# A change to a kernel

A Trainium2 kernel in raw Bass. Each change is traced through the code before it is run; then its result is given, and at the end why.

## The inputs

From the reference program:

~~~python
D_MODEL = 1024
BATCH = 1
SEQ = 256
DEPTH = 2
N_MIXERS = 2
N_A_LAYERS = (DEPTH + 1) // 2
N_B_LAYERS = DEPTH // 2
N_HEADS = 16
HEAD_DIM = 64
N_KV_HEADS = 4
GROUP = N_HEADS // N_KV_HEADS
IDX_HEADS = 8
IDX_DIM = 64
TOPK_MAX = 256
Q_BLOCK = 128
Q_W = N_HEADS * HEAD_DIM
KV_W = N_KV_HEADS * HEAD_DIM
IQ_W = IDX_HEADS * IDX_DIM
DSA_WIDTHS = (Q_W, KV_W, KV_W, IQ_W, IDX_DIM, IDX_HEADS)
DSA_IN = sum(DSA_WIDTHS)
DSA_SPLITS = tuple(int(s) for s in np.cumsum(DSA_WIDTHS)[:-1])
RWKV_HEAD = 64
RWKV_HEADS = D_MODEL // RWKV_HEAD
DECAY_LORA = 64
AAA_LORA = 64
GATE_LORA = 160
GN_EPS = 64e-5
D_FF = 2816
N_MOD = 9
RMS_EPS = 1e-6
kernel_name = "hybrid_dsa_rwkv7_macaron_adaln"
~~~

The reference program's inputs, by name, type and shape:

~~~text
x: float32 [1, 256, 1024]
c: float32 [1, 1024]
ada_w: float32 [2, 1024, 9216]
ada_b: float32 [2, 9216]
ffn_w_gu: float32 [2, 2, 1024, 5632]
ffn_w_down: float32 [2, 2, 2816, 1024]
dsa_w_in: float32 [1, 1024, 2120]
dsa_q_norm: float32 [1, 64]
dsa_k_norm: float32 [1, 64]
dsa_ik_norm: float32 [1, 64]
dsa_w_out: float32 [1, 1024, 1024]
rwkv_mu: float32 [1, 6, 1024]
rwkv_w_rkv: float32 [1, 3, 1024, 1024]
rwkv_w0: float32 [1, 1024]
rwkv_w1: float32 [1, 1024, 64]
rwkv_w2: float32 [1, 64, 1024]
rwkv_a0: float32 [1, 1024]
rwkv_a1: float32 [1, 1024, 64]
rwkv_a2: float32 [1, 64, 1024]
rwkv_g1: float32 [1, 1024, 160]
rwkv_g2: float32 [1, 160, 1024]
rwkv_k_k: float32 [1, 1024]
rwkv_k_a: float32 [1, 1024]
rwkv_r_k: float32 [1, 16, 64]
rwkv_ln_w: float32 [1, 1024]
rwkv_ln_b: float32 [1, 1024]
rwkv_w_out: float32 [1, 1024, 1024]
~~~

## The kernel

This version passes the check below. Parts that the changes do not touch are left out, as marked.

~~~python
from contextlib import ExitStack
import concourse.bass as bass
from concourse import mybir
P = 128
F32 = mybir.dt.float32
F32R = mybir.dt.float32r
BF16 = mybir.dt.bfloat16
ALU = mybir.AluOpType
ACT = mybir.ActivationFunctionType
AX = mybir.AxisListType
RMS_EPS = 1e-6
def trunk(nc, a, out):
    SEQ, D = a["x"].shape[1:]
    TT = SEQ // P
    KD = D // P
    FF = a["ffn_w_down"].shape[2]
    FB = 256
    NB = FF // FB
    HD = 64
    QH = a["dsa_w_out"].shape[1] // HD
    KVH = 4
# ... lines 22 to 24 left out
    CH = 32
    NC = SEQ // CH
    RH = a["rwkv_r_k"].shape[1]
    WA, GL = a["rwkv_w1"].shape[2], a["rwkv_g1"].shape[2]
# ... lines 29 to 33 left out
    HALF = 512
# ... lines 35 to 47 left out
    with ctx:
# ... lines 49 to 79 left out
        stat = place("stat", [P, 16])
# ... lines 81 to 135 left out
        mix_w = place("mix_w", [P, KD, SEQ], at=gu_at + 24 * K1)
        mix_a = place("mix_a", [P, KD, SEQ], at=gl_at + 24 * K1)
        mix_g = place("mix_g", [P, KD, SEQ], at=r0)
        mix_v = place("mix_v", [P, KD, SEQ], at=gu_at + 24 * K1)
        mix_r = place("mix_r", [P, KD, SEQ], at=gl_at + 24 * K1)
        mixes = [mix_k, mix_v, mix_r]
        hid_wa = place("hid_wa", [P, SEQ], at=r0 + 16 * K1)
        hid_g = place("hid_g", [P, 2, SEQ], at=r0 + 17 * K1)
        kk_junk = place("kk_junk", [P, 8, HD], BF16, at=r0 + 19 * K1)
        sigT = place("sigT", [P, KD, SEQ], at=dn_at + 32 * K1)
        aT = place("aT", [P, KD, SEQ], at=dn_at + 40 * K1)
# ... lines 147 to 150 left out
        decay_before, negT = sigT, sigT
        bT, kdT, rT = aT, gain, decay_in
# ... lines 153 to 155 left out
        v_tok = place("v_tok", [P, TT, D], at=r0)
        r_tok = place("r_tok", [P, TT, HALF], at=dn_at + 28 * K1)
        inv = place("inv", [P, TT, RH, CH], at=dn_at + 8 * K1)
        Aak = place("ak", [P, TT, RH, CH], at=dn_at + 12 * K1)
# ... lines 160 to 162 left out
        U = place("U", [P, TT, D], at=raw2_at)
        b_end = place("b_end", [P, KD, SEQ], at=gu_at + 24 * K1)
        g2 = place("g2", [P, 2, D], at=gl_at + 24 * K1)
        a_tok = place("a_tok", [P, TT, D], at=gu_at)
        b_tok = place("b_tok", [P, TT, D], at=dn_at + 32 * K1)
        kd_tok = place("kd_tok", [P, TT, D], at=gl_at + 8 * K1)
        rp = [place("rp_0", [P, RH, 2, CH], at=dn_at + 28 * K1), place("rp_1", [P, RH, 2, CH], at=dn_at + 12 * K1)]
# ... lines 170 to 175 left out
        y_tok = [place("y_tok_0", [P, D], at=dn_at + 8 * K1), place("y_tok_1", [P, D], at=dn_at + 16 * K1)]
        gn_sq = place("gn_sq", [P, D], at=dn_at + 20 * K1)
        S_part = place("S_part", [P, KD, HD], at=dn_at + 24 * K1)
        S = place("S", [P, KD, HD], at=r0 + 16 * K1)
# ... lines 180 to 188 left out
        bank = [ctx.enter_context(nc.psum_tensor(f"bank{i}", [P, HALF], F32)) for i in range(8)]
        acc = [[bank[0], bank[1]], [bank[2], bank[3]]]
        G = [bank[4], bank[5]]
        TB = [bank[6], bank[7]]
# ... lines 193 to 254 left out
        rwkv_in = sem("rwkv_in")
        lora1_in = sem("lora1_in")
        lora2_in = sem("lora2_in")
        uT_ready = sem("uT_ready")
        mix_ready = sem("mix_ready")
# ... lines 260 to 262 left out
        lora_ready = sem("lora_ready")
        wa_hid_ready = sem("wa_hid_ready")
        wa_ready = sem("wa_ready")
        wa_out = sem("wa_out")
# ... lines 267 to 272 left out
        tok_out = sem("tok_out")
        ba_ready = sem("ba_ready")
        ba_out = sem("ba_out")
        inv_saved = sem("inv_saved")
        inv_loaded = sem("inv_loaded")
        inv_made = sem("inv_made")
        inv_stored = sem("inv_stored")
        inv_back = [sem("inv_back_0"), sem("inv_back_1")]
        x1_ready = sem("x1_ready")
        x1_out = sem("x1_out")
        wt_ready = sem("wt_ready")
        wt_out = sem("wt_out")
# ... lines 285 to 288 left out
        ys_ready = sem("ys_ready")
# ... lines 290 to 297 left out
        b_end_ready = sem("b_end_ready")
# ... lines 299 to 307 left out
        m_split = sem("m_split")
# ... lines 309 to 322 left out
        GROUPS = [(0, "ik", None, 0), (1, "iq", 0, 0), (2, "iq", 1, 0), (3, "q", 0, 0), (6, "q", 0, 4), (7, "k", 0, 0),
# ... lines 324 to 326 left out
        K_BLOCK, V_BLOCK, R_BLOCK, RWKV_OUT0 = 40, 42, 44, 46
        SLOTS = ((0, 0), (0, 1), (1, 0))
        MIX_K, MIX_V, MIX_R = range(3)
        def slot_of(n, i):
            return SLOTS[(2 * (n - K_BLOCK) + i) % 3]
        inv_dram = [nc.dram_tensor(f"inverse_{i}", [TT * 4 * RH, CH * CH], F32, kind="Internal").ap() for i in range(2)]
        g_ready_rwkv = sem("g_ready_rwkv")
# ... lines 334 to 341 left out
        def run_blocks(eng, f, step):
            for first, count, loop in blocks_of(f):
# ... lines 344 to 347 left out
                else:
                    with eng.Fori(first, first + count - 1, 2) as b:
                        step(b, first % 2, first < nv)
                        step(b + 1, (first + 1) % 2, first < nv)
        def by_e(x, e):
# ... lines 353 to 358 stand in the diff
            x = a["x"].rearrange("b (t p) d -> p (b t) d", p=P)
# ... lines 360 to 442 left out
            def rwkv(q):
# ... lines 444 to 468 left out
                for name, dst in (("rwkv_w1", w1), ("rwkv_a1", a1)):
                    sp.dma_start(dst[:], a[name][0].rearrange("(k p) n -> p k n", p=P)).then_inc(lora1_in, 16)
                sp.wait_ge(uT_ready, 4)
                sp.dma_start(wa2[0:WA, :], a["rwkv_w2"][0]).then_inc(lora2_in, 16)
                sp.dma_start(wa2[WA:2 * WA, :], a["rwkv_a2"][0]).then_inc(lora2_in, 16)
                load_projection(V_BLOCK, w_v, 0)
                sp.wait_ge(lora_ready, 2)
# ... lines 476 to 491 stand in the diff
                sp.wait_ge(mix_split, 6)
                sp.dma_start(g2[:, 0, :], a["rwkv_g2"][0, 0:P, :]).then_inc(lora1_in, 16)
                sp.dma_start(g2[0:GL - P, 1, :], a["rwkv_g2"][0, P:GL, :]).then_inc(lora1_in, 16)
                load_projection(RWKV_OUT0, a["rwkv_w_out"][0], 0)
# ... lines 496 to 503 stand in the diff
            ffn(0)
# ... lines 505 to 557 left out
        def _(pe):
# ... lines 559 to 791 left out
            def rwkv(q):
                turn_tile(q, 1)
                pe.wait_ge(lora1_in, 3 * 16)
                pe.wait_ge(uT_ready, 4)
                hs = lambda hh: slice(hh * HD, (hh + 1) * HD)
                half_of = lambda e: slice(e * HD, (e + 1) * HD)
# ... lines 798 to 805 stand in the diff
                    rows = slice(e * WA, (e + 1) * WA)
                    for m in range(KD):
                        mm = nc.tensor.matmul(bank[m // 2][:, m % 2 * SEQ:(m % 2 + 1) * SEQ],
# ... lines 809 to 821 stand in the diff
                            mm = products(out[t][:], xT_hi[:, k, ts], xT_lo[:, k, ts], gu_hi[cols_of], gu_lo[cols_of],
                                          k == 0, k == KD - 1)
                        if i:
                            mm.then_inc(g_ready[t], 1)
                    if i == 0:
                        mm.then_inc(half_done, 1)
# ... lines 828 to 849 left out
                def ak():
                    pe.wait_ge(ba_out, 2)
                    pe.wait_ge(kd_ready, 2)
                    for j in range(KD):
                        for n in range(NC):
                            for e in range(2):
                                part = (half_of(e), j, chunk_of(n))
                                t, cc = divmod(n, 4)
                                mm = nc.tensor.matmul(bank[e][chunk_of(cc), (8 * t + j) * CH:(8 * t + j + 1) * CH],
                                                      kdT[part], negT[part], start=True, stop=True,
# ... lines 860 to 869 stand in the diff
                                                      skip_group_check=True, tile_position=(cc * CH, cc * CH))
                            yield j, e, mm
# ... lines 872 to 878 stand in the diff
                def turn_r(d):
                    into = G if d == 0 else bank[2:4]
                    pe.wait_ge(proj_out, 10 + 2 * d)
                    for t in range(TT):
                        for j in range(4):
# ... lines 884 to 899 stand in the diff
                        mm = nc.tensor.matmul(G[i][0:c1 - c0, 0:SEQ], g1[:, k, c0:c1], mix_g[:, k, :],
                                              start=k == 0, stop=k == KD - 1)
                    mm.then_inc(lora_ready, 1)
# ... lines 903 to 915 stand in the diff
# ... lines 916 to 919 left out
                pe.wait_ge(ba_out, 4)
# ... lines 921 to 923 left out
# ... lines 924 to 942 stand in the diff
                            for i, sta in enumerate((bT, kdT)):
                                for e in range(2):
                                    part = (half_of(e), j, chunk_of(4 * t + cc))
                                    mm = nc.tensor.matmul(into[e][chunk_of(cc), (2 * j + i) * CH:(2 * j + i + 1) * CH],
                                                          sta[part], rT[part], start=True, stop=True,
                                                          tile_position=(e * HD, cc * CH))
                                    if j == KD - 1 and cc == 3 and i:
                                        mm.then_inc(pairs_mm, 1)
# ... lines 951 to 966 stand in the diff
                    for hh in range(RH):
# ... lines 968 to 973 left out
                for c in range(NC - 1):
                    if c < 4:
                        pe.wait_ge(g_out, c + 1)
# ... lines 977 to 988 stand in the diff
# ... lines 989 to 994 left out
# ... lines 995 to 1015 stand in the diff
                    if c:
                        pe.wait_ge(s_ready, c)
                        for j in range(KD):
                            for e in range(2):
                                mm = nc.tensor.matmul(u0s[t][e][rows, j * HD:(j + 1) * HD], WT[half_of(e), j, ts],
                                                      S[half_of(e), j, :], start=False, stop=True, skip_group_check=True,
                                                      tile_position=(e * HD, cc * CH))
                                if j == KD - 1:
                                    mm.then_inc(u_mm, 1)
# ... lines 1025 to 1048 stand in the diff
                        for k in range(4):
                            mm = nc.tensor.transpose(into[d][:, k * P:(k + 1) * P],
# ... lines 1051 to 1057 stand in the diff
                front_products(j)
# ... lines 1059 to 1066 left out
        def _(act):
# ... lines 1068 to 1200 left out
            def rwkv(q):
                def round_half(n, i):
                    b = 2 * (n - K_BLOCK) + i
                    par, half = slot_of(n, i)
                    if b >= 3:
                        m, before = divmod(b - 3, 2)
                        if before:
                            act.wait_ge(g_ready[1], K_BLOCK + m + 1)
                        else:
                            act.wait_ge(half_done, m + 1)
                    act.wait_ge(raw_in[i], 32 * n + 32)
# ... lines 1212 to 1218 stand in the diff
                        ks = slice(4 * half, 4 * half + 4)
                        nc.scalar.copy(xT_hi[:, ks, :], mixes[m][:, ks, :]).then_inc(mix_hi_ready, 1)
                def projected(n, banks, dst):
                    for t in range(TT):
                        act.wait_ge(g_ready[t], n + 1)
                        nc.scalar.copy(dst(t), banks[t][:]).then_inc(proj_out, 1)
                def lora_hidden(i, dst, src, fn):
                    act.wait_ge(lora_ready, i + 1)
                    nc.scalar.activation(dst, src, fn).then_inc(wa_hid_ready, 1)
                def lora_sigmoid(e, dst):
                    for m in range(KD):
                        act.wait_ge(wa_ready, 4 * e + m // 2 + 1)
                        nc.scalar.activation(dst[:, m, :], bank[m // 2][:, m % 2 * SEQ:(m % 2 + 1) * SEQ],
                                             ACT.Sigmoid, bias=cols[:, e, m:m + 1]).then_inc(wa_out, 1)
                def kk_squares(d):
                    for t in range(TT):
                        act.wait_ge(kk_made, 2 * d + t + 1)
                        if d or t:
                            act.wait_ge(kk_squared, 16 * d + 8 * t)
                        for hh in range(8):
                            n = 32 + 16 * d + 8 * t + hh
                            nc.scalar.activation(kk_junk[:, hh, :], kk_toks[d][:, t, hh * HD:(hh + 1) * HD], ACT.Square,
                                                 accum_out=rstat[:, n:n + 1]).then_inc(kk_squared, 1)
                def kk_roots(d):
# ... lines 1243 to 1269 stand in the diff
                projected(K_BLOCK + 1, TB, lambda t: k_toks[1][:, t, :])
                round_mix(MIX_V)
                kk_squares(1)
# ... lines 1273 to 1278 stand in the diff
                projected(V_BLOCK + 1, bank[2:4], lambda t: v_tok[:, t, HALF:D])
# ... lines 1280 to 1291 left out
                x1_to_U(1, bank[0:2])
# ... lines 1293 to 1299 stand in the diff
                    nc.scalar.copy(dsts[what][:, t, d * HALF:(d + 1) * HALF], ring[i % 4][:]).then_inc(tok_out, 1)
                round_block(RWKV_OUT0, 1, free=True, halves=range(0, 1))
                for t in range(TT):
                    for d in range(2):
                        act.wait_ge(g_ready_rwkv, 2 * t + d + 1)
                        nc.scalar.copy(g_tok[:, t, d * HALF:(d + 1) * HALF], ring[2 * t + d][:]).then_inc(g_out, 1)
# ... lines 1306 to 1311 stand in the diff
                def wt_out_of(c, src):
                    act.wait_ge(wt_ready, c + 1)
                    nc.scalar.copy(WT[:, :, c * CH:(c + 1) * CH], src[:, 0:KD * CH].rearrange("p (j c) -> p j c", c=CH)
                                   ).then_inc(wt_out, 1)
                def m_out(i, src):
                    t, d = divmod(i, 2)
                    act.wait_ge(turned, 24 + i + 1)
                    nc.scalar.copy(xT_hi[:, 4 * d:4 * d + 4, t * P:(t + 1) * P], src[:].rearrange("p (k c) -> p k c", k=4)
                                   ).then_inc(m_hi, 1)
# ... lines 1321 to 1329 left out
                for c in range(NC):
                    t, cc = divmod(c, 4)
                    rows = chunk_rows(cc)
                    act.wait_ge(u_mm, 2 * c + 2)
# ... lines 1334 to 1350 stand in the diff
                    elif c == 6:
                        y_root(0)
                for i in range(2):
                    m_out(i, G[i])
# ... lines 1355 to 1361 stand in the diff
            def ffn(f, q):
# ... lines 1363 to 1446 left out
        def _(dve):
# ... lines 1448 to 1517 left out
            def rest_of_block(n, par, width=HALF, buf=raw, halves=range(2)):
                for i in halves:
                    ks = slice(4 * i, 4 * i + 4)
                    dve.wait_ge(hi_ready[i], n + 1)
                    nc.vector.tensor_tensor(gu_lo[:, par, ks, 0:width],
                                            buf[:, i, 0:4 * width].rearrange("p (k c) -> p k c", k=4),
                                            gu_hi[:, par, ks, 0:width].bitcast(F32), ALU.subtract).then_inc(split[i], 1)
# ... lines 1525 to 1582 left out
            def rwkv(q):
                def rest_half(n, i):
                    par, half = slot_of(n, i)
                    ks = slice(4 * half, 4 * half + 4)
                    dve.wait_ge(hi_ready[i], n + 1)
                    nc.vector.tensor_tensor(gu_lo[:, par, ks, :], raw[:, i, :].rearrange("p (k c) -> p k c", k=4),
                                            gu_hi[:, par, ks, :].bitcast(F32), ALU.subtract).then_inc(split[i], 1)
                dve.wait_ge(rwkv_in, 10 * 16)
                chain(nc.vector.memset(rk_heads[:], 0.0))
                for e in range(2):
                    rows = slice(e * HD, (e + 1) * HD)
                    nc.vector.tensor_copy(rk_heads[rows, :, e], cols[rows, 4, :]).then_inc(zeroed, 1)
# ... lines 1595 to 1599 left out
                nc.vector.tensor_tensor(xxT[:, :, 1:SEQ], uT[:, :, 0:SEQ - 1], uT[:, :, 1:SEQ], ALU.subtract
# ... lines 1601 to 1611 stand in the diff
                        dve.wait_ge(mix_hi_ready, 2 * m + half + 1)
                        nc.vector.tensor_tensor(xT_lo[:, ks, :], mixes[m][:, ks, :], xT_hi[:, ks, :].bitcast(F32),
                                                ALU.subtract).then_inc(mix_split, 1)
# ... lines 1615 to 1647 left out
                def ba_masked(d):
                    for e in range(2):
                        src = (bank[e], TB[e])[d]
                        dve.wait_ge(ba_ready, 2 * d + e + 1)
                        for t in range(TT):
                            dst = inv[:, t, :, :].rearrange("p (d j e) c -> p d j e c", d=2, e=2)[:, d, :, e, :]
                            ins = nc.vector.tensor_tensor(dst, src[:, t * P:(t + 1) * P].rearrange("p (j c) -> p j c", c=CH),
                                                          mask_of(0, 4), ALU.mult)
                        ins.then_inc(ba_out, 1)
# ... lines 1657 to 1671 left out
                def r_scaled(d):
                    for t in range(TT):
                        src = (G, bank[2:4])[d][t]
                        dve.wait_ge(turned, 8 + 2 * d + t + 1)
                        ins = nc.vector.tensor_tensor(part_of(rT, d, t), four(src), part_of(decay_in, d, t), ALU.mult)
                    ins.then_inc(r_ready, 1)
                def b_to_end():
                    per_chunk = lambda x: x[:].rearrange("p k (n c) -> p k n c", c=CH)
# ... lines 1680 to 1696 stand in the diff
                                             sigT[:].rearrange("p k c -> p (k c)"), 0.0, ALU.mult, ALU.add
# ... lines 1698 to 1709 stand in the diff
                chain(ins)
# ... lines 1711 to 1733 stand in the diff
                    tmp = inv_tmp[:, 0:n * n].rearrange("p (u s) -> p u s", u=n)
# ... lines 1735 to 1739 left out
                    else:
# ... lines 1741 to 1759 stand in the diff
                rp_masked(0)
# ... lines 1761 to 1767 left out
                def late_start():
                    dve.wait_ge(bonus_out, 1)
                    for t in range(TT):
                        ins = nc.vector.tensor_tensor(heads_of(late[:, t, :]), heads_of(v_tok[:, t, :]),
                                                      each_head(rstat_of(0, t)), ALU.mult)
                    chain(ins)
                def late_shift():
                    dve.wait_ge(ln_in, 3 * 16)
                    chain(nc.vector.tensor_tensor(late[:], late[:], ln[:, 1:2, :].broadcast_to([P, TT, D]), ALU.add))
                def late_gate():
                    dve.wait_ge(g_out, 4)
                    chain(nc.vector.tensor_tensor(late[:], late[:], g_tok[:], ALU.mult))
                def gate_scale():
                    chain(nc.vector.tensor_tensor(g_tok[:], g_tok[:], ln[:, 0:1, :].broadcast_to([P, TT, D]), ALU.mult))
# ... lines 1782 to 1789 left out
                def y_scaled(t, d):
# ... lines 1791 to 1798 left out
                    nc.vector.tensor_tensor(yd, yd, late[:, t, ds], ALU.add).then_inc(m_ready[t], 1)
                def rest_of_y(i, src):
                    t, d = divmod(i, 2)
                    dve.wait_ge(m_hi, i + 1)
# ... lines 1803 to 1813 stand in the diff
                    rows = chunk_rows(cc)
# ... lines 1815 to 1817 left out
                    if c < NC - 1:
# ... lines 1819 to 1826 left out
# ... lines 1827 to 1855 stand in the diff
                    rest_of_y(i, G[i])
                y_var(1)
# ... lines 1858 to 1864 stand in the diff
# ... lines 1865 to 2070 left out
~~~

## The check

Each version is built for the chip and then run in the instruction-level simulator with its race detector on. The run must end, and the outputs must be finite and agree with the reference within bounds. A version can fail by a data race, a semaphore race, a deadlock, NaN or inf, wrong values, a read of memory that it has not written, or a refusal by the build. The simulator fills memory that was never written with NaN and refuses most reads of bytes that still belong to an earlier tile.

## Change 1, to the kernel above

~~~diff
--- before.py
+++ after.py
@@ -353,6 +353,11 @@
             return x.rearrange("p (j e c) -> p j e c", e=2, c=HD)[:, :, e, :]
         def chunk_rows(c):
             return slice(c * CH, (c + 1) * CH)
+        def dram_block(i, t, c):
+            rows = slice((4 * t + c) * RH, (4 * t + c + 1) * RH)
+            return inv_dram[i][rows, :].rearrange("h (s u) -> s h u", s=CH)
+        def sbuf_block(t, c):
+            return inv[chunk_rows(c), t, :, :]
         block = ctx.enter_context(nc.Block())
         @block.sync
         def _(sp):
@@ -476,16 +481,10 @@
                 sp.dma_start(kk_row[:], a["rwkv_k_k"].broadcast_to([P, D])).then_inc(ln_in, 16)
                 load_projection(V_BLOCK, w_v, 1)
                 load_half(R_BLOCK, w_r, 0, 0)
-                blocks = [(t, c) for t in range(TT) for c in range(4)]
-                def dram_block(i, t, c):
-                    rows = slice((4 * t + c) * RH, (4 * t + c + 1) * RH)
-                    return inv_dram[i][rows, :].rearrange("h (s u) -> s h u", s=CH)
-                def sbuf_block(t, c):
-                    return inv[chunk_rows(c), t, :, :]
                 sp.wait_ge(ba_out, 4)
-                for t, c in blocks:
-                    sp.dma_start(dram_block(0, t, c), sbuf_block(t, c)).then_inc(inv_saved, 16)
-                sp.wait_ge(inv_saved, 16 * len(blocks))
+                for c in range(4):
+                    sp.dma_start(dram_block(0, 0, c), sbuf_block(0, c)).then_inc(inv_saved, 16)
+                sp.wait_ge(inv_saved, 8 * 16)
                 sp.dma_start(inv_in[:].rearrange("p s u -> p (s u)"), inv_dram[0]).then_inc(inv_loaded, 16)
                 load_half(R_BLOCK, w_r, 0, 1)
                 load_projection(R_BLOCK, w_r, 1)
@@ -496,8 +495,8 @@
                 sp.wait_ge(inv_made, 1)
                 sp.dma_start(inv_dram[1], inv_out[:].rearrange("p s u -> p (s u)")).then_inc(inv_stored, 16)
                 sp.wait_ge(inv_stored, 16)
-                for t, c in blocks:
-                    sp.dma_start(sbuf_block(t, c), dram_block(1, t, c)).then_inc(inv_back[t], 16)
+                for c in range(4):
+                    sp.dma_start(sbuf_block(0, c), dram_block(1, 0, c)).then_inc(inv_back[0], 16)
                 for i, name in enumerate(("rwkv_ln_w", "rwkv_ln_b")):
                     sp.dma_start(ln[:, i, :], a[name].broadcast_to([P, D])).then_inc(ln_in, 16)
                 load_projection(RWKV_OUT0, a["rwkv_w_out"][0], 1)
@@ -798,8 +797,11 @@
                 chunk_of = lambda c: slice(c * CH, (c + 1) * CH)
                 def lora_in(i):
                     w, mix, out_ap = ((w1, mix_w, TB[0][0:WA, 0:SEQ]), (a1, mix_a, TB[1][P - WA:P, 0:SEQ]))[i]
-                    pe.wait_ge(mix_ready, i + 2)
                     for k in range(KD):
+                        if i == 0:
+                            pe.wait_ge(mix_ready, k + 1)
+                        elif k == 0:
+                            pe.wait_ge(mix_ready, KD + 2)
                         mm = nc.tensor.matmul(out_ap, w[:, k, :], mix[:, k, :], start=k == 0, stop=k == KD - 1)
                     mm.then_inc(lora_ready, 1)
                 def lora_out(e):
@@ -809,13 +811,13 @@
                                               wa2[rows, m * P:(m + 1) * P], hid_wa[rows, :], start=True, stop=True)
                         if m % 2:
                             mm.then_inc(wa_ready, 1)
-                def project(n, i, out):
+                def project(n, i, out, tiles=range(TT)):
                     par, half = slot_of(n, i)
                     first = n - n % 2
                     pe.wait_ge(split[i], n + 1)
                     if n == first:
                         pe.wait_ge(mix_split, n - K_BLOCK + i + 1)
-                    for t in range(TT):
+                    for t in tiles:
                         ts = slice(t * P, (t + 1) * P)
                         for k in range(4 * i, 4 * i + 4):
                             cols_of = (slice(None), par, 4 * half + k % 4, slice(None))
@@ -860,10 +862,10 @@
                                                       tile_position=(e * HD, cc * CH))
                                 if j == KD - 1 and n == NC - 1:
                                     mm.then_inc(pairs_mm, 1)
-                def by_chunk(t, sta, mov, into, chunks=range(4), first=True):
+                def by_chunk(sta, mov, into, es=range(2), first=True):
                     for j in range(KD):
-                        for e in range(2):
-                            for cc in chunks:
+                        for e in es:
+                            for cc in range(4):
                                 rows = chunk_of(cc)
                                 mm = nc.tensor.matmul(into[e][rows, j * HD:(j + 1) * HD], sta(rows, 2 * j + e),
                                                       mov(rows, 2 * j + e), start=first and j == 0, stop=True,
@@ -872,7 +874,7 @@
                 def x1(t, into):
                     pe.wait_ge(pairs_out, 2)
                     pe.wait_ge(proj_out, 8)
-                    for j, e, mm in by_chunk(t, lambda rows, hh: Aak[rows, t, hh, :], lambda rows, hh: v_tok[rows, t, hs(hh)],
+                    for j, e, mm in by_chunk(lambda rows, hh: Aak[rows, t, hh, :], lambda rows, hh: v_tok[rows, t, hs(hh)],
                                              into):
                         if j == KD - 1:
                             mm.then_inc(x1_ready, 1)
@@ -884,16 +886,17 @@
                             mm = nc.tensor.transpose(into[t][:, j * P:(j + 1) * P], r_tok[:, t, j * P:(j + 1) * P], ident[:])
                         mm.then_inc(turned, 1)
                 lora_in(0)
+                pe.wait_ge(lora2_in, 2 * 16)
+                pe.wait_ge(wa_hid_ready, 1)
+                lora_out(0)
                 project(K_BLOCK, 0, G)
                 lora_in(1)
                 project(K_BLOCK, 1, G)
-                pe.wait_ge(lora2_in, 2 * 16)
                 pe.wait_ge(wa_hid_ready, 2)
-                lora_out(0)
-                project(K_BLOCK + 1, 0, TB)
                 pe.wait_ge(wa_out, KD)
                 lora_out(1)
-                pe.wait_ge(mix_ready, 4)
+                project(K_BLOCK + 1, 0, TB)
+                pe.wait_ge(mix_ready, KD + 3)
                 pe.wait_ge(proj_out, 2)
                 for i, (c0, c1) in enumerate(((0, P), (P, GL))):
                     for k in range(KD):
@@ -903,13 +906,14 @@
                 project(K_BLOCK + 1, 1, TB)
                 pe.wait_ge(wa_out, 2 * KD)
                 turn_k(0)
+                ba(0)
                 pe.wait_ge(wa_hid_ready, 4)
                 project(V_BLOCK, 0, G)
-                ba(0)
                 pe.wait_ge(kd_ready, 1)
                 turn_k(1)
-                project(V_BLOCK, 1, G)
+                project(V_BLOCK, 1, G, range(0, 1))
                 ba(1)
+                project(V_BLOCK, 1, G, range(1, 2))
                 pe.wait_ge(kd_ready, 2)
                 project(V_BLOCK + 1, 0, bank[2:4])
                 project(V_BLOCK + 1, 1, bank[2:4])
@@ -924,19 +928,30 @@
                 turn_r(0)
                 project(R_BLOCK + 1, 1, bank[2:4])
                 turn_r(1)
-                srcs = [negT, b_end, kdT]
+                srcs = [negT, kdT, b_end]
                 ring = TB + bank[0:2]
-                pe.wait_ge(b_end_ready, 1)
                 for i in range(12):
                     what, t, d = i // 4, i // 2 % 2, i % 2
                     if i >= 4:
                         pe.wait_ge(tok_out, i - 3)
                     else:
                         pe.wait_ge(x1_out, i + 1)
+                    if i == 8:
+                        pe.wait_ge(b_end_ready, 1)
                     for j in range(4):
                         mm = nc.tensor.transpose(ring[i % 4][:, j * P:(j + 1) * P],
                                                  srcs[what][:, 4 * d + j, t * P:(t + 1) * P], ident[:])
                     mm.then_inc(turned, 1)
+                pe.wait_ge(lora1_in, 5 * 16)
+                for t in range(TT):
+                    ts = slice(t * P, (t + 1) * P)
+                    for d in range(2):
+                        ds = slice(d * HALF, (d + 1) * HALF)
+                        pe.wait_ge(tok_out, 9 + 2 * t + d)
+                        nc.tensor.matmul(ring[2 * t + d][:], hid_g[:, 0, ts], g2[:, 0, ds], start=True, stop=False)
+                        mm = nc.tensor.matmul(ring[2 * t + d][:], hid_g[0:GL - P, 1, ts], g2[0:GL - P, 1, ds],
+                                              start=False, stop=True)
+                        mm.then_inc(g_ready_rwkv, 1)
                 def pairs(t, into):
                     for j in range(KD):
                         for cc in range(4):
@@ -951,16 +966,6 @@
                 pe.wait_ge(r_ready, 2)
                 pairs(0, G)
                 pairs(1, bank[2:4])
-                pe.wait_ge(lora1_in, 5 * 16)
-                for t in range(TT):
-                    ts = slice(t * P, (t + 1) * P)
-                    for d in range(2):
-                        ds = slice(d * HALF, (d + 1) * HALF)
-                        pe.wait_ge(tok_out, 9 + 2 * t + d)
-                        nc.tensor.matmul(ring[2 * t + d][:], hid_g[:, 0, ts], g2[:, 0, ds], start=True, stop=False)
-                        mm = nc.tensor.matmul(ring[2 * t + d][:], hid_g[0:GL - P, 1, ts], g2[0:GL - P, 1, ds],
-                                              start=False, stop=True)
-                        mm.then_inc(g_ready_rwkv, 1)
                 def state_update(c, sta, values, out_bank):
                     t, cc = divmod(c, 4)
                     rows = chunk_of(cc)
@@ -977,12 +982,12 @@
                     else:
                         pe.wait_ge(kv_out, c - 3)
                     state_update(c, kd_tok, v_tok, ring[c % 4]).then_inc(kv_mm, 1)
-                def outputs(t, what, values, into, chunks=range(4), first=False):
-                    for _, _, mm in by_chunk(t, lambda rows, hh: rp[t][rows, hh, what, :],
-                                             lambda rows, hh: values[rows, t, hs(hh)], into, chunks, first):
+                def outputs(t, what, values, into, es=range(2), first=False):
+                    for _, _, mm in by_chunk(lambda rows, hh: rp[t][rows, hh, what, :],
+                                             lambda rows, hh: values[rows, t, hs(hh)], into, es, first):
                         pass
                     return mm
-                ys = [G, bank[0:2]]
+                ys = [G, [bank[3], bank[0]]]
                 u0s = [bank[0:2], TB]
                 pe.wait_ge(pairs_out, 4)
                 outputs(0, 1, v_tok, ys[0], first=True)
@@ -995,21 +1000,27 @@
                 mm.then_inc(bonus_ready, 1)
                 def u0(t):
                     pe.wait_ge(inv_back[t], 4 * 16)
-                    for j, e, mm in by_chunk(t, lambda rows, hh: inv[rows, t, hh, :], lambda rows, hh: U[rows, t, hs(hh)], u0s[t]):
+                    for j, e, mm in by_chunk(lambda rows, hh: inv[rows, t, hh, :], lambda rows, hh: U[rows, t, hs(hh)], u0s[t]):
                         if t == 0 and j == KD - 1:
                             mm.then_inc(u_mm, 1)
-                def wt(t, cc, into):
-                    rows = chunk_of(cc)
-                    for hh in range(RH):
-                        e, j = hh % 2, hh // 2
-                        mm = nc.tensor.matmul(into[half_of(e), j * CH:(j + 1) * CH], a_tok[rows, t, hs(hh)], inv[rows, t, hh, :],
-                                              start=True, stop=True, tile_position=(cc * CH, e * HD))
-                    mm.then_inc(wt_ready, 1)
+                def wt(t, into):
+                    for j in range(KD):
+                        for cc, dst in into:
+                            rows = chunk_of(cc)
+                            for e in range(2):
+                                hh = 2 * j + e
+                                mm = nc.tensor.matmul(dst[half_of(e), j * CH:(j + 1) * CH], a_tok[rows, t, hs(hh)],
+                                                      inv[rows, t, hh, :], start=True, stop=True,
+                                                      tile_position=(cc * CH, e * HD))
+                            if j == KD - 1:
+                                mm.then_inc(wt_ready, 1)
                 pe.wait_ge(kv_out, NC - 1)
                 u0(0)
                 pe.wait_ge(bonus_out, 1)
-                for cc, into in enumerate(bank[2:4] + TB):
-                    wt(0, cc, into)
+                wt(0, list(enumerate(bank[2:4] + TB)))
+                pe.wait_ge(wt_out, 4)
+                u0(1)
+                wt(1, [(0, bank[2]), (1, bank[3])])
                 for c in range(NC):
                     t, cc = divmod(c, 4)
                     rows, ts = chunk_of(cc), chunk_of(c)
@@ -1025,24 +1036,25 @@
                         for j in range(KD):
                             for e in range(2):
                                 nc.tensor.matmul(ys[t][e][rows, j * HD:(j + 1) * HD], rT[half_of(e), j, ts],
-                                                 S[half_of(e), j, :], start=t == 1 and j == 0, stop=True,
+                                                 S[half_of(e), j, :], start=False, stop=True,
                                                  skip_group_check=True, tile_position=(e * HD, cc * CH))
                     pe.wait_ge(u_ready, 2 * c + 2)
                     if c == 0:
-                        pe.wait_ge(wt_out, 1)
+                        pe.wait_ge(wt_out, 5)
                     if c < NC - 1:
                         state_update(c, b_tok, U, bank[2]).then_inc(s_mm, 1)
-                    mm = outputs(t, 0, U, ys[t], [cc])
-                    if t == 1:
-                        mm = outputs(t, 1, v_tok, ys[t], [cc])
-                    if cc == 3:
-                        mm.then_inc(ys_ready, 1)
-                    if c == 0:
-                        pe.wait_ge(wt_out, 4)
-                        u0(1)
-                    if c < 4:
-                        pe.wait_ge(wt_out, 2 if c == 0 else c + 4)
-                        wt(1, c, bank[3])
+                    if c < 2:
+                        pe.wait_ge(wt_out, 6 + c)
+                        wt(1, [(2 + c, bank[3])])
+                    elif c == 2:
+                        pe.wait_ge(wt_out, 8)
+                        outputs(1, 1, v_tok, ys[1], range(0, 1), True)
+                    elif c == 3:
+                        outputs(1, 1, v_tok, ys[1], range(1, 2), True)
+                        outputs(0, 0, U, ys[0], range(0, 1))
+                    elif c == 4:
+                        outputs(0, 0, U, ys[0], range(1, 2)).then_inc(ys_ready, 1)
+                outputs(1, 0, U, ys[1]).then_inc(ys_ready, 1)
                 def turn_y(t, into):
                     for d in range(2):
                         pe.wait_ge(m_ready[t], d + 1)
@@ -1051,7 +1063,7 @@
                                                      y_tok[t][:, (4 * d + k) * P:(4 * d + k + 1) * P], ident[:])
                         mm.then_inc(turned, 1)
                 turn_y(0, G)
-                mixer_out(q, RWKV_OUT0, 1, m_split, lambda: turn_y(1, bank[2:4]))
+                mixer_out(q, RWKV_OUT0, 1, m_split, lambda: turn_y(1, bank[1:3]))
             pe.wait_ge(consts, 6)
             pe.wait_ge(c_ready, 3)
             for j in range(3):
@@ -1212,7 +1224,7 @@
                     nc.scalar.copy(gu_hi[:, par, 4 * half:4 * half + 4, :], raw[:, i, :].rearrange("p (k c) -> p k c", k=4)
                                    ).then_inc(hi_ready[i], 1)
                 def round_mix(m):
-                    act.wait_ge(mix_ready, (1, 5, 6)[m])
+                    act.wait_ge(mix_ready, KD + (1, 4, 5)[m])
                     if m != MIX_K:
                         act.wait_ge(g_ready[1], K_BLOCK + 2 * m)
                     for half in range(2):
@@ -1243,27 +1255,36 @@
                     act.wait_ge(kk_squared, 16 * d + 16)
                     r = rstat[:, 32 + 16 * d:48 + 16 * d]
                     nc.scalar.activation(r, r, ACT.Sqrt).then_inc(root_ready, 1)
+                def save_inverse():
+                    act.wait_ge(ba_out, 4)
+                    for c in range(4):
+                        nc.scalar.dma_start(dram_block(0, 1, c), sbuf_block(1, c)).then_inc(inv_saved, 16)
+                def inverse_back():
+                    act.wait_ge(inv_stored, 16)
+                    for c in range(4):
+                        nc.scalar.dma_start(sbuf_block(1, c), dram_block(1, 1, c)).then_inc(inv_back[1], 16)
                 deviation(q, 1)
                 turned_tile(q, 1, plain=True)
                 act.wait_ge(g_ready[1], K_BLOCK)
+                nc.scalar.activation(stat[:, 9:10], stat[:, 8:9], ACT.Tanh)
                 round_half(K_BLOCK + 1, 0)
+                lora_hidden(0, hid_wa[0:WA, :], TB[0][0:WA, 0:SEQ], ACT.Tanh)
                 round_mix(MIX_K)
-                lora_hidden(0, hid_wa[0:WA, :], TB[0][0:WA, 0:SEQ], ACT.Tanh)
+                act.wait_ge(rwkv_in, 10 * 16)
+                lora_sigmoid(0, sigT)
                 round_half(K_BLOCK + 1, 1)
                 lora_hidden(1, hid_wa[P - WA:P, :], TB[1][P - WA:P, 0:SEQ], ACT.Copy)
-                act.wait_ge(rwkv_in, 10 * 16)
                 projected(K_BLOCK, G, lambda t: k_toks[0][:, t, :])
-                round_half(V_BLOCK, 0)
-                lora_sigmoid(0, sigT)
-                kk_squares(0)
+                lora_sigmoid(1, aT)
                 act.wait_ge(cum_ready, 1)
                 nc.scalar.activation(decay_in[:], cum[:], ACT.Exp, scale=-DECAY).then_inc(decay_out, 1)
                 act.wait_ge(cum_ready, 2)
                 act.wait_ge(decay_out, 1)
                 nc.scalar.activation(cum[:], cum[:], ACT.Exp, scale=DECAY).then_inc(decay_out, 1)
                 nc.scalar.activation(decay_before[:], decay_before[:], ACT.Exp, scale=-DECAY).then_inc(decay_out, 1)
+                round_half(V_BLOCK, 0)
+                kk_squares(0)
                 round_half(V_BLOCK, 1)
-                lora_sigmoid(1, aT)
                 lora_hidden(2, hid_g[:, 0, :], G[0][:, 0:SEQ], ACT.Sigmoid)
                 lora_hidden(3, hid_g[0:GL - P, 1, :], G[1][0:GL - P, 0:SEQ], ACT.Sigmoid)
                 kk_roots(0)
@@ -1273,6 +1294,7 @@
                 kk_roots(1)
                 round_half(V_BLOCK + 1, 0)
                 round_half(V_BLOCK + 1, 1)
+                save_inverse()
                 act.wait_ge(turned, 8)
                 projected(V_BLOCK, G, lambda t: v_tok[:, t, 0:HALF])
                 round_half(R_BLOCK, 0)
@@ -1293,7 +1315,7 @@
                 act.wait_ge(turned, 10)
                 projected(R_BLOCK + 1, bank[2:4], lambda t: r_tok[:, t, :])
                 ring = TB + bank[0:2]
-                dsts = [a_tok, b_tok, kd_tok]
+                dsts = [a_tok, kd_tok, b_tok]
                 for i in range(12):
                     what, t, d = i // 4, i // 2 % 2, i % 2
                     act.wait_ge(turned, 12 + i + 1)
@@ -1306,6 +1328,7 @@
                 for c in range(NC - 1):
                     act.wait_ge(kv_mm, c + 1)
                     nc.scalar.copy(kv[:, c, :], ring[c % 4][:]).then_inc(kv_out, 1)
+                inverse_back()
                 act.wait_ge(bonus_ready, 1)
                 nc.scalar.copy(rstat[:, 0:2 * RH], bank[2][:, 0:2 * RH]).then_inc(bonus_out, 1)
                 round_block(RWKV_OUT0, 1, free=True, halves=range(1, 2))
@@ -1334,17 +1357,17 @@
                     nc.scalar.copy(by_e(U[rows, t, :], 1), u0s[t][1][rows, :].rearrange("p (j c) -> p j c", c=HD)
                                    ).then_inc(u_ready, 1)
                     if c == 0:
-                        for cc, src in enumerate(bank[2:4] + TB):
+                        for cc, src in enumerate(bank[2:4] + TB + bank[2:4]):
                             wt_out_of(cc, src)
-                    if c < 4:
-                        wt_out_of(4 + c, bank[3])
+                    if c < 2:
+                        wt_out_of(6 + c, bank[3])
                     if c == 3:
                         round_block(RWKV_OUT0 + 1, 0, free=True, halves=range(0, 1))
+                    elif c == 4:
                         act.wait_ge(ys_ready, 1)
                         for e in range(2):
                             nc.scalar.copy(by_e(y_tok[0][:], e), G[e][:].rearrange("p (j c) -> p j c", c=HD)
                                            ).then_inc(y_out, 1)
-                    elif c == 4:
                         round_block(RWKV_OUT0 + 1, 0, free=True, halves=range(1, 2))
                     elif c == 5:
                         y_squares(0)
@@ -1355,7 +1378,7 @@
                 y_squares(1)
                 y_root(1)
                 for i in range(2, 4):
-                    m_out(i, bank[i])
+                    m_out(i, bank[i - 1])
                 root_table()
                 deviation(q + 1, 0)
                 turned_tile(q + 1, 0)
@@ -1601,11 +1624,12 @@
                                         ).then_inc(zeroed, 1)
                 nc.vector.tensor_scalar(xxT[:, :, 0:1], uT[:, :, 0:1], -1.0, None, ALU.mult).then_inc(zeroed, 1)
                 dve.wait_ge(zeroed, 4)
-                def mix_in(i, dst):
+                def mix_in(i, dst, each=False):
                     for k in range(KD):
                         ins = nc.vector.scalar_tensor_tensor(out=dst[:, k, :], in0=xxT[:, k, :], scalar=mu[:, i, k:k + 1],
                                                              in1=uT[:, k, :], op0=ALU.mult, op1=ALU.add)
-                    ins.then_inc(mix_ready, 1)
+                        if each or k == KD - 1:
+                            ins.then_inc(mix_ready, 1)
                 def rest_of_mix(m):
                     for half in range(2):
                         ks = slice(4 * half, 4 * half + 4)
@@ -1680,17 +1704,11 @@
                     nc.vector.tensor_tensor(per_chunk(b_end), per_chunk(bT),
                                             chunk_decay[:].unsqueeze(3).broadcast_to([P, KD, NC, CH]), ALU.mult
                                             ).then_inc(b_end_ready, 1)
+                mix_in(3, mix_w, True)
                 mix_in(1, mix_k)
-                mix_in(3, mix_w)
                 rest_of_mix(MIX_K)
                 mix_in(4, mix_a)
                 rest_half(K_BLOCK + 1, 0)
-                mix_in(5, mix_g)
-                rest_half(K_BLOCK + 1, 1)
-                dve.wait_ge(lora_ready, 2)
-                mix_in(2, mix_v)
-                mix_in(0, mix_r)
-                rest_half(V_BLOCK, 0)
                 dve.wait_ge(wa_out, KD)
                 dve.wait_ge(zeroed, 6)
                 nc.vector.tensor_tensor_scan(cum[:].rearrange("p k c -> p (k c)"), keep[:],
@@ -1698,12 +1716,17 @@
                                              ).then_inc(cum_ready, 1)
                 dve.wait_ge(cum_ready, 1)
                 nc.vector.tensor_tensor(decay_before[:], cum[:], sigT[:], ALU.subtract).then_inc(cum_ready, 1)
+                mix_in(5, mix_g)
+                rest_half(K_BLOCK + 1, 1)
+                dve.wait_ge(lora_ready, 2)
+                mix_in(2, mix_v)
                 dve.wait_ge(ln_in, 16)
                 kk_scaled(0)
+                mix_in(0, mix_r)
                 dve.wait_ge(decay_out, 1)
                 nc.vector.tensor_copy(chunk_decay[:], decay_in[:].rearrange("p k (n c) -> p k n c", c=CH)[:, :, :, CH - 1])
-                rest_half(V_BLOCK, 1)
                 dve.wait_ge(wa_out, 2 * KD)
+                dve.wait_ge(mix_ready, KD + 5)
                 for k in range(KD):
                     ins = nc.vector.tensor_scalar(gain[:, k, :], aT[:, k, :], cols[:, 3, k:k + 1], cols[:, 5, k:k + 1],
                                                   ALU.mult, ALU.add)
@@ -1711,23 +1734,25 @@
                 dve.wait_ge(decay_out, 2)
                 chain(nc.vector.tensor_tensor(aT[:], aT[:], cum[:], ALU.mult))
                 chain(nc.vector.tensor_tensor(gain[:], gain[:], cum[:], ALU.mult))
+                rest_half(V_BLOCK, 0)
                 kk_norm(0)
                 kk_scaled(1)
                 dve.wait_ge(decay_out, 3)
                 ab(0)
+                rest_of_mix(MIX_V)
                 kd(0)
-                rest_of_mix(MIX_V)
                 kk_norm(1)
                 dve.wait_ge(masks_made, 11)
                 ba_masked(0)
-                rest_half(V_BLOCK + 1, 0)
+                rest_half(V_BLOCK, 1)
                 ab(1)
                 kd(1)
-                rest_half(V_BLOCK + 1, 1)
-                ba_masked(1)
-                rest_half(R_BLOCK, 0)
+                rest_half(V_BLOCK + 1, 0)
                 chain(nc.vector.memset(inv_out[:], 0.0))
                 chain(nc.vector.memset(inv_out[:].rearrange("p s u -> p (s u)")[:, 0:CH * CH:CH + 1], 1.0))
+                ba_masked(1)
+                rest_half(V_BLOCK + 1, 1)
+                rest_half(R_BLOCK, 0)
                 dve.wait_ge(inv_loaded, 16)
                 for s_ in range(CH - 2, -1, -1):
                     n = CH - 1 - s_
@@ -1741,19 +1766,20 @@
                         ins.then_inc(inv_made, 1)
                     if n == 10:
                         rest_of_mix(MIX_R)
-                    elif n == 13:
+                    elif n == 12:
                         rest_half(R_BLOCK, 1)
-                    elif n == 15:
+                    elif n == 14:
                         ak_masked()
-                    elif n == 18:
+                    elif n == 17:
                         rest_half(R_BLOCK + 1, 0)
-                    elif n == 21:
+                    elif n == 20:
                         rest_half(R_BLOCK + 1, 1)
-                    elif n == 23:
+                    elif n == 22:
                         b_to_end()
-                    elif n == 27:
+                    elif n == 26:
                         r_scaled(0)
-                r_scaled(1)
+                    elif n == 29:
+                        r_scaled(1)
                 dve.wait_ge(r_ready, 2)
                 nc.vector.tensor_tensor(rk[:], rT[:], kdT[:], ALU.mult).then_inc(rk_ready, 1)
                 rest_of_block(RWKV_OUT0, 1, halves=range(0, 1))
@@ -1803,11 +1829,6 @@
                     part = (slice(None), slice(4 * d, 4 * d + 4), slice(t * P, (t + 1) * P))
                     nc.vector.tensor_tensor(xT_lo[part], four(src), xT_hi[part].bitcast(F32), ALU.subtract
                                             ).then_inc(m_split, 1)
-                late_start()
-                late_shift()
-                late_gate()
-                gate_scale()
-                rest_of_block(RWKV_OUT0, 1, halves=range(1, 2))
                 u0s = [bank[0:2], TB]
                 for c in range(NC):
                     t, cc = divmod(c, 4)
@@ -1827,29 +1848,38 @@
                         nc.vector.tensor_tensor(S[:], S_part[:], bank[2][:].rearrange("p (j c) -> p j c", c=HD), ALU.add
                                                 ).then_inc(s_ready, 1)
                         dve.wait_ge(s_ready, c + 1)
-                    if c == 3:
+                    if c == 0:
+                        late_start()
+                    elif c == 1:
+                        late_shift()
+                    elif c == 2:
+                        late_gate()
+                    elif c == 3:
+                        gate_scale()
+                        rest_of_block(RWKV_OUT0, 1, halves=range(1, 2))
+                    elif c == 4:
                         rest_of_block(RWKV_OUT0 + 1, 0, halves=range(0, 1))
-                    elif c == 4:
                         dve.wait_ge(y_out, 2)
                         y_mean(0, y_tok[0][:])
-                        rest_of_block(RWKV_OUT0 + 1, 0, halves=range(1, 2))
                     elif c == 5:
                         for e in range(2):
                             ye = by_e(y_tok[0][:], e)
                             mean = each_head(rstat_of(96, 0)).rearrange("p (j e) c -> p j e c", e=2)[:, :, e, :]
                             nc.vector.tensor_tensor(ye, ye, mean, ALU.subtract).then_inc(gn_step, 1)
+                        rest_of_block(RWKV_OUT0 + 1, 0, halves=range(1, 2))
                     elif c == 6:
                         y_var(0)
                 for d in range(2):
                     y_scaled(0, d)
                 dve.wait_ge(ys_ready, 2)
                 mean = rstat_of(96, 1).rearrange("p (j e) -> p j e", e=2)
+                y_banks = [bank[3], bank[0]]
                 for e in range(2):
-                    ins = nc.vector.tensor_reduce(mean[:, :, e], bank[e][:].rearrange("p (j c) -> p j c", c=HD), AX.X, ALU.add)
+                    ins = nc.vector.tensor_reduce(mean[:, :, e], y_banks[e][:].rearrange("p (j c) -> p j c", c=HD), AX.X, ALU.add)
                 chain(ins)
                 chain(nc.vector.tensor_scalar(rstat_of(96, 1), rstat_of(96, 1), 1.0 / HD, None, ALU.mult))
                 for e in range(2):
-                    nc.vector.tensor_tensor(by_e(y_tok[1][:], e), bank[e][:].rearrange("p (j c) -> p j c", c=HD),
+                    nc.vector.tensor_tensor(by_e(y_tok[1][:], e), y_banks[e][:].rearrange("p (j c) -> p j c", c=HD),
                                             mean[:, :, e].unsqueeze(2).broadcast_to([P, 8, HD]), ALU.subtract
                                             ).then_inc(gn_step, 1)
                 for i in range(2):
@@ -1858,7 +1888,7 @@
                 for d in range(2):
                     y_scaled(1, d)
                 for i in range(2, 4):
-                    rest_of_y(i, bank[i])
+                    rest_of_y(i, bank[i - 1])
                 out_and_norm(q, RWKV_OUT0)
             def out_and_norm(q, n0):
                 mixer_residual(q, 0, n0)
~~~

### Trace

1. The hunks, in order.
- Helpers: `dram_block` and `sbuf_block` move to outer scope. SP saves and restores only tile 0 of `inv`, and waits `inv_saved` at 8*16.
- PE: `lora_in` waits `mix_ready` per k. `project` takes tiles. `by_chunk` takes `es` and always runs four chunks.
- PE order: `lora_out(0)` and `ba(0)` come earlier, and `project(V_BLOCK, 1, G)` is split around `ba(1)`.
- Turns: `srcs`/`dsts` become a, kd, b. The g2 products move ahead of `pairs`.
- Chunk loop: `ys[1]` is now bank 3 and bank 0, `wt` is batched, `u0(1)` is earlier, outputs run over whole tiles, and `turn_y(1)` uses banks 1 and 2.
- ACT: reordered, with a Tanh on `stat`, `save_inverse`, `inverse_back`, and new `wt_out_of` and `m_out` sources.
- DVE: mixes, scan and halves reordered, slots of the inverse loop shifted, late work moved inside the chunk loop, `y_banks` added.

2. Are the `mix_ready` counts right? KD = 8. `mix_in(3, mix_w, True)` gives 1..8, then k 9, a 10, g 11, v 12, r 13. `lora_in(0)` waits k+1, `lora_in(1)` waits 10 and the g product waits 11. `KD + (1, 4, 5)[m]` gives 9, 12, 13. All match. `mix_v` reuses the bytes of `mix_w`, and `mix_r` those of `mix_a`. Both are written after `lora_ready` 2, by which time both LoRA products are complete.

3. Does the early part form a cycle? PE stops at `wa_hid_ready, 1`. ACT reaches `lora_hidden(0)` after `round_half(K_BLOCK + 1, 0)`, whose b=2 needs no PE progress. SP loads wa2 after `uT_ready` 4. PE then runs `lora_out(0)` and ACT reads banks 0..3. `round_half(K_BLOCK + 1, 1)` has b=3 and waits `half_done` 1, from `project(K_BLOCK, 0, G)`, whose `mix_split` comes from `rest_of_mix(MIX_K)`; ACT passed `round_mix` before. The scan waits `wa_out` 8, all from that point. `lora_out(1)` overwrites the banks after `wa_out` 8. `project(K_BLOCK + 1, 0, TB)` follows `wa_hid_ready` 2, so both TB readers are done. No cycle.

4. V blocks. V half 0 has b=4 and needs `g_ready[1]` at 41. Half 1 has b=5 and needs `half_done` 2. DVE does `rest_half(V_BLOCK, 1)` after `ba_masked(0)`; PE issues `ba(0)` before both V products, so no wait points backward. PE `turn_k(1)` precedes V half 1, and DVE's `ab(1)` follows that half. The split product gives `g_ready[0]` before `ba(1)` and `g_ready[1]` after it, one increment each. ACT's `save_inverse` waits `ba_out` 4. DVE needs only `rest_half(V_BLOCK + 1, 0)` and `ba(1)` for that, both independent of later ACT work.

5. Can the two DMA queues meet `inv_saved` early? Eight DMAs add 128 and the only printed wait is for all 128, so no partial set can satisfy it. The Trainium skill's DMA page says only the full increment means landed data, and here every share is required. `inv_back[1]` receives four increments from ACT and PE waits 64. `inverse_back` waits `inv_stored` 16, so the DRAM write is complete. The restore cannot overtake the save reads, because `inv_saved` precedes `inv_loaded`.

6. Does `inverse_back` block what the solve needs? `r_scaled(1)` at n=29 waits for `turn_r(1)`, which needs `projected(R_BLOCK + 1, ...)`. ACT does that before the ring. The b turns at i=8 wait for `b_end_ready` at n=22. DVE waits for none of ACT's later entries before `inv_made`.

7. Does the new turn order clobber a source? `b_tok` shares dn_at + 32K with `negT`. It is written from i=8, after turns 0..3 read `negT`. `kd_tok` at gl_at + 8K is slot (0, 1), last used by b=10 (R_BLOCK+1 half 0), finished on PE before the ring. `a_tok` takes slot (0, 0), last used by b=9. The g product for bank `ring[2t+d]` waits `tok_out` 9+2t+d, exactly the copy out of that bank. The bytes of `g_tok`, `kv`, `cum` and `gain` are placed in omitted lines, so overlaps there cannot be tested.

8. `wt` accounting. `wt(0)` raises `wt_ready` 1..4 on banks 2, 3, 6, 7. PE waits `wt_out` 4, then `u0(1)` takes TB and `wt(1)` takes banks 2 and 3 (counts 5, 6). ACT at c=0 copies all six, having only needed `u_mm` 2 from `u0(0)`. At c=0 PE waits `wt_out` 5 before bank 2 is reused and 6 before chunk 6 enters bank 3. At c=1 it waits 7 for chunk 7, and at c=2 it waits 8. ACT's sources match. Chunks issued together go to different banks, so different row tiles do not share one.

9. Is `ys[1]` opened safely? At c=2, e=0 opens bank 3 after `wt_out` 8. At c=3, e=1 opens bank 0, which held the tile 0 U sums. `u_ready` 8 is already waited, so its last quadrant is read. j=0 starts once in each of four quadrants; later j overwrite cleared columns. The Trainium skill's PSUM page states that clearing is per bank and quadrant, which fits. At c=4..7 state products use `start=False` and add. `outputs(1, 0, U, ys[1])` follows `u_ready` 16.

10. Tile 0. At c=3 and c=4 `outputs(0, 0, U, ...)` has all of U tile 0 through `u_ready` 8. `ys_ready` 1 comes with e=1. ACT at c=4 copies G into `y_tok[0]`, whose bytes are `inv`. PE's last `inv` read was at c=1, before that increment. DVE at c=4 waits `y_out` 2 after giving `s_ready`, and PE's c=4 needs nothing beyond that. No cycle.

11. Late work. `rest_of_block(RWKV_OUT0, 1, halves=range(1, 2))` at c=3 releases raw half 1. ACT needs the reloaded half at c=4. Half 0 is rounded at c=3 over `a_tok`, after `wt_out` 8. `late_start` at c=0 has `bonus_out`. All late steps precede `y_scaled`.

12. Last banks. `turn_y(1, bank[1:3])`, `m_out(i, bank[i - 1])` and `rest_of_y(i, bank[i - 1])` agree on banks 1 and 2. Bank 1 was last read at c=3 and bank 2 by the S update at c=6. DVE reads banks 3 and 0 after `ys_ready` 2. Does `mixer_out` hold a result in bank 1 when its callback runs? Its body is left out, so this stays open.

13. The Tanh reads `stat[:, 8:9]`. Its writer is in omitted lines, so it is also open.

14. No printed line shows a fault. The riskiest new access is bank 0 as a `ys[1]` accumulator while it served `u0s[0]`. `pe.wait_ge(u_ready, 2 * c + 2)` at c=3 closes it. The open risks are `mixer_out`'s banks and unseen overlays under the reordered writes. The forecast is a pass.

Verdict before the run: it passes the check (chance of passing: 68 in 100).

### Result

The version passed the check. It also gave the right result on a Trainium2 chip.

## Why change 1 passed

A near version failed with a data race:

~~~text
RaceCondition: Single-core race (core 0)
WRITE(gain_116) without proper synchronization with prior op READ(uT_96) which is DVE instruction #964, but this WRITE is only synchronized with DVE instructions through #953.
Prior Instruction I-10246 : DVE TensorScalarPtr out=[dt.float32@mix_r_107_set:[[2048, 128], [1, 256]]] in=[dt.float32@xxT_97_set:[[2048, 128], [1, 256]], dt.float32@mu_63_set:[[48, 128], [1, 1]], dt.float32@uT_96_set:[[2048, 128], [1, 256]]] op0=AluOpType.mult reverse0=False op1=AluOpType.add reverse1=False apply_transpose=False is_tensor_scalar_addr=False is_scalar_tensor_tensor=True is_tensor_tensor_scan=False negate_second_output=False 
[cut]
~~~

From that version to this one:

~~~diff
--- before.py
+++ after.py
@@ -1727,4 +1727,5 @@
                 nc.vector.tensor_copy(chunk_decay[:], decay_in[:].rearrange("p k (n c) -> p k n c", c=CH)[:, :, :, CH - 1])
                 dve.wait_ge(wa_out, 2 * KD)
+                dve.wait_ge(mix_ready, KD + 5)
                 for k in range(KD):
                     ins = nc.vector.tensor_scalar(gain[:, k, :], aT[:, k, :], cols[:, 3, k:k + 1], cols[:, 5, k:k + 1],
~~~

The change moves `mix_in(0, mix_r)` down to just ahead of the `gain` writes. Before it, `dve.wait_ge(cum_ready, 1)` stood between them. That wait names the completion of the scan, a later DVE instruction, so it covered the `uT` reads.

In the new order only `dve.wait_ge(decay_out, 1)`, a `tensor_copy` and `dve.wait_ge(wa_out, 2 * KD)` would separate them. Both waits count ACT activations and do not show that the mix reads ended.

`dve.wait_ge(mix_ready, KD + 5)` does. The increments are 8 for `mix_w`, then one each for k, a, g, v, r. That makes 13, and the last comes from the final instruction of `mix_in(0, mix_r)`.

The near version lacks exactly this line. Its message names `WRITE(gain_116)` against `READ(uT_96)` by DVE instruction #964, a `mix_r_107` mix, with synchronization only through #953. The message thus pairs two names over overlapping bytes; their placement is not printed. The rule comes from the message: DVE program order alone does not satisfy the race detector for a write after a read. The Trainium skill measures same-engine read-after-write hazards on the Vector engine, not this write-after-read case. The near version on a chip: not run.

The trace in hindsight. The forecast was right, but no step decided the main risk. Step 1's DVE line omits the added `mix_ready` wait, and step 2 checks the other counts only. Step 7 says the bytes of `gain` "cannot be tested" and goes no further. Step 14 names bank 0 as riskiest; its closing wait is sound, yet the near race lay elsewhere.

Step 4 is false where "DVE needs only `rest_half(V_BLOCK + 1, 0)` and `ba(1)`": before `ba_masked(1)` it also issues `ab(1)`, `kd(1)` and two `inv_out` memsets.

Steps 7, 12 and 13 rested on left-out lines. The pass settles their doubts for the simulator; the chip run gave the right result.

To carry over. When Vector instructions are reordered so that a write follows reads of a buffer that may share its bytes, find a wait met by the completion of those reads or of a later Vector instruction; a wait on another engine's unrelated work does not serve.
